# A change to a kernel

A Trainium2 kernel in raw Bass. Each change is traced through the code before it is run; then its result is given, and at the end why.

## The inputs

From the reference program:

~~~python
D_MODEL = 1024
BATCH = 1
SEQ = 256
DEPTH = 2
CHUNK = 64
N_A_LAYERS = DEPTH // 2
N_B_LAYERS = DEPTH - N_A_LAYERS
HEAD_DIM = 64
N_HEADS_A = D_MODEL // HEAD_DIM
N_HEADS_B = D_MODEL // HEAD_DIM
N_KV_HEADS_B = 4
GROUP_B = N_HEADS_B // N_KV_HEADS_B
WINDOW = 128
WINDOW_CHUNKS = WINDOW // CHUNK
Q_BLOCK = 128
D_FF = 2816
RMS_EPS = 1e-6
MACARON_WEIGHT = 0.5
N_NORMS = 6
kernel_name = "yoco_fox_swa_sink_macaron"
_drawn_inputs = setup_inputs
def setup_inputs(seed: int = 0) -> dict:
    key = jax.random.key(seed)
    ks = jax.random.split(key, 16)
    D, F = D_MODEL, D_FF
    hd_a = N_HEADS_A * HEAD_DIM
    hd_b = N_HEADS_B * HEAD_DIM
    kv_b = N_KV_HEADS_B * HEAD_DIM
    nrm = lambda k, shape, fan_in: jax.random.normal(k, shape, jnp.float32) * fan_in ** -0.5
    return {
        "x": jax.random.normal(ks[0], (BATCH, SEQ, D), jnp.float32),
        "ffn_w_gate": nrm(ks[1], (DEPTH, 2, D, F), D),
        "ffn_w_up": nrm(ks[2], (DEPTH, 2, D, F), D),
        "ffn_w_down": nrm(ks[3], (DEPTH, 2, F, D), F),
        "norm_g": 1.0 + 0.05 * jax.random.normal(ks[4], (DEPTH, N_NORMS, D), jnp.float32),
        "a_w_in": nrm(ks[5], (N_A_LAYERS, D, 3 * hd_a + N_HEADS_A), D),
        "a_b_f": jax.random.uniform(ks[6], (N_A_LAYERS, N_HEADS_A), jnp.float32, 1.0, 6.0),
        "a_w_o": nrm(ks[7], (N_A_LAYERS, hd_a, D), hd_a),
        "kv_norm_g": 1.0 + 0.05 * jax.random.normal(ks[8], (D,), jnp.float32),
        "b_w_kv": nrm(ks[9], (D, 2 * kv_b), D),
        "b_w_q": nrm(ks[10], (N_B_LAYERS, D, hd_b), D),
        "b_sinks": 0.5 * jax.random.normal(ks[11], (N_B_LAYERS, N_HEADS_B), jnp.float32),
        "b_w_o": nrm(ks[12], (N_B_LAYERS, hd_b, D), hd_b),
    }
def setup_inputs(seed=0):
    import zlib
    import numpy as np
    out = dict(_drawn_inputs(seed))
    spreads = {}
    factors = {}
    for name, (base, spread) in spreads.items():
        noise = np.random.default_rng([zlib.crc32(name.encode()), seed]).standard_normal(out[name].shape)
        drawn = base * np.exp(spread * noise) if base else spread * noise
        out[name] = __import__('jax').numpy.asarray(drawn.astype(out[name].dtype))
    for name, factor in factors.items():
        out[name] = (out[name] * factor).astype(out[name].dtype)
    return out
~~~

## The kernel

This version passes the check below. Parts that the changes do not touch are left out, as marked.

~~~python
from contextlib import ExitStack
import numpy as np
import concourse.bass as bass
from concourse import mybir
F32 = mybir.dt.float32
F32R = mybir.dt.float32r
ALU = mybir.AluOpType
ACT = mybir.ActivationFunctionType
AX = mybir.AxisListType
P = 128
NB = 2
D = 1024
DC = D // P
F = 2816
FC = 256
STEPS = F // FC
DH = 64
H = D // DH
PAIRS = H // 2
KVH = 4
COLS = 512
RING = 3
DMAS = 2
EPS = 1e-6
SEG = 3 * P
MASKED = -1.0e38
FAR = 1.0e38
GAINS = 3
GU = (0, 1)
HT = 2
Y = 4
SC = (0, 1)
PTB = (2, 3)
OT = 4
CB = 6
V0_BANKS = (2, 3)
FIRST_ROWS = (5, 6)
Q1_BANKS = (7, 6)
ROWS = (5, 7)
def constants():
    k, s = np.arange(P)[:, None], np.arange(P)[None, :]
    ident = np.eye(P)
    tri = k <= s
    diag = np.where(s <= k, 0.0, MASKED)
    causal = np.concatenate([diag, np.zeros((P, P)), diag], 1)
    q0, q1, keys = k, k + P, np.arange(2 * P)[None, :]
    def band(q, key):
        near = (key // 64 <= q // 64) & (key // 64 >= q // 64 - 1)
        return np.where(near, np.abs(q - key), FAR)
    dist = np.concatenate([band(q0, keys[:, :P]), band(q1, keys)], 1)
    return np.concatenate([ident, tri, np.ones((P, P)), causal, dist], 1).astype(np.float32)
def trunk(nc, x_in, w_gate, w_up, w_down, norm_g, a_w_in, a_b_f, a_w_o, kv_norm_g, b_w_kv, b_w_q,
          b_sinks, b_w_o, tables, out):
    ctx = ExitStack()
    with ctx:
        def sb(name, shape, dt=F32):
            return ctx.enter_context(nc.sbuf_tensor(name, shape, dt))
        def sem(name):
            return ctx.enter_context(nc.semaphore(name))
# ... lines 60 to 71 left out
        ht_last_lo = sb("ht_last_lo", [P, 2, NB * P], F32R)
        zeros = sb("zeros", [P, COLS], F32R)
        rows = sb("rows", [P, NB, COLS])
        silu = rows[:, 0, :].rearrange("p (t f) -> p t f", t=NB)
# ... lines 76 to 81 left out
        decay = sb("decay", [P, 2, SEG])
        table = sb("table", [P, 3 * P + 2 * SEG])
        ident, tri, ones = table[:, 0:P], table[:, P:2 * P], table[:, 2 * P:3 * P]
        tri_ones = table[:, P:3 * P]
        causal, dist = table[:, 3 * P:3 * P + SEG], table[:, 3 * P + SEG:]
        wf_raw = sb("wf_raw", [P, DC, H])
        wf_hi = sb("wf_hi", [P, DC, P], F32R)
        wf_lo = sb("wf_lo", [P, DC, P], F32R)
        f_rows = sb("f_rows", [H, NB * P])
        fz = sb("fz", [P, 4, NB, H])
        logf = sb("logf", [P, NB, H])
        c_tok = sb("c_tok", [P, NB, H])
        c_t = sb("c_t", [H, NB * P])
        bf = sb("bf", [P, H])
        sinks = sb("sinks", [P, H])
        half_power = sb("half_power", [P, 1])
        unread = sb("unread", [P, 8])
        ss_y = sb("ss_y", [P, NB, 2])
        ss_x = sb("ss_x", [P, NB])
        r_y = sb("r_y", [P, NB])
        r_x = sb("r_x", [P, NB])
        r_tmp = sb("r_tmp", [P, 2, NB])
        mx = sb("mx", [P, 2, 2, NB])
        neg_mx = sb("neg_mx", [P, 2, 2, NB])
        sums = sb("sums", [P, 2, 2, NB])
# ... lines 107 to 109 left out
        ps = ctx.enter_context(nc.psum_tensor("ps", [P, 8, 512], F32))
        raw_landed = [sem(f"raw_landed{i}") for i in range(RING)]
        hi_ready, lo_ready, unit_used = sem("hi_ready"), sem("lo_ready"), sem("unit_used")
        hi_half_ready, lo_half_ready = sem("hi_half_ready"), sem("lo_half_ready")
        x_landed = [sem(f"x_landed{t}") for t in range(NB)]
        gain_landed = [sem(f"gain_landed{i}") for i in range(GAINS)]
        ident_landed, table_landed, small_landed = sem("ident_landed"), sem("table_landed"), sem("small_landed")
        out_done = sem("out_done")
        zeros_ready, wf_hi_ready, wf_ready = sem("zeros_ready"), sem("wf_hi_ready"), sem("wf_ready")
        pool_step, dve_step, act_step = sem("pool_step"), sem("dve_step"), sem("act_step")
        sq_y_ready, r_y_ready, sq_x_ready, r_x_ready = (sem("sq_y_ready"), sem("r_y_ready"), sem("sq_x_ready"),
                                                        sem("r_x_ready"))
        x_ready, xg_ready, xt_raw = sem("x_ready"), sem("xg_ready"), sem("xt_raw")
        xt_hi_ready, xt_ready = sem("xt_hi_ready"), sem("xt_ready")
        gu0_ready, silu_ready, hid_ready, ht_raw = (sem("gu0_ready"), sem("silu_ready"), sem("hid_ready"),
                                                    sem("ht_raw"))
        ht_hi_ready, ht_ready, y0_ready = sem("ht_hi_ready"), sem("ht_ready"), sem("y0_ready")
        f_raw, f_rows_ready, f_t_raw, fz_ready, fe_ready = (sem("f_raw"), sem("f_rows_ready"), sem("f_t_raw"),
                                                            sem("fz_ready"), sem("fe_ready"))
        logf_ready, c_raw, c_ready = sem("logf_ready"), sem("c_raw"), sem("c_ready")
        rows_act, rows_dve, rows_t = sem("rows_act"), sem("rows_dve"), sem("rows_t")
        heads_act, heads_dve = sem("heads_act"), sem("heads_dve")
        cb_raw, decay_ready, sc_raw, logits_done = (sem("cb_raw"), sem("decay_ready"), sem("sc_raw"),
                                                    sem("logits_done"))
        neg_mx_ready, exp_ready, probs_ready = sem("neg_mx_ready"), sem("exp_ready"), sem("probs_ready")
        pt_raw, pt_ready, ot_raw, ot_hi_ready, ot_ready = (sem("pt_raw"), sem("pt_ready"), sem("ot_raw"),
                                                           sem("ot_hi_ready"), sem("ot_ready"))
        N_FFN, N_FOX, N_KV, N_SWA = 3 * STEPS, 16, 2, 8
        U_FFN0 = 0
        U_FOX = U_FFN0 + N_FFN
        U_FFN1 = U_FOX + N_FOX
        U_KV = U_FFN1 + N_FFN
        U_FFN2 = U_KV + N_KV
        U_SWA = U_FFN2 + N_FFN
        U_FFN3 = U_SWA + N_SWA
        U_FFN = [U_FFN0, U_FFN1, U_FFN2, U_FFN3]
        QK = [0, 4, 6, 10]
        V = [2, 8]
        F_OUT, S_OUT = 12, 4
        ROW_ORDER = ["qk0", "v0", "qk1", "qk2", "v1", "qk3", "kv", "q0", "q1"]
        TURN_ORDER = ["qk0", "qk1", "qk2", "qk3", "kv", "q0", "q1"]
        FFN_PREP = [0, 2, 4, 6]
        P_FOX, P_KV, P_SWA = 1, 3, 5
        VERSION = [0, 1, 2, 3, 3, 4, 5]
        GAIN_ROWS = [(0, 0), (0, 1), (0, 2), (0, 3), (0, 4), (0, 5), None, (1, 0), (1, 1), (1, 2), (1, 3), (1, 4),
                     (1, 5)]
        PRE = [0, 2, 4, 6, 7, 9, 11]
        POST = [1, 3, 5, 8, 10, 12]
        BOUNDARY = {1: 0, 2: 1, 3: 2, 5: 3, 6: 4}
        SUBLAYERS = len(POST)
        WEIGHT = [4.0, 1.0, 4.0, 4.0, 1.0, 4.0]
        QS = 2 * NB
        def made(order, name):
            return order.index(name) + 1
        def ot_bank(pair):
            last = pair % PAIRS - (PAIRS - 2)
            return OT if last < 0 else SC[last]
        def turn_banks(name):
            return PTB if name == "q0" else ROWS
        def looped(i):
            return not isinstance(i, int)
# ... lines 171 to 173 left out
            def load_gain(m):
                before = m - GAINS
                if before >= 0 and before in PRE:
                    sp.wait_ge(xg_ready, QS * (PRE.index(before) + 1))
                elif before >= 0:
                    sp.wait_ge(x_ready, QS * (POST.index(before) + 1))
                row = GAIN_ROWS[m]
                src = kv_norm_g if row is None else norm_g[row[0], row[1]]
                sp.dma_start(gains[:, m % GAINS, :], src.partition_broadcast(P)).then_inc(gain_landed[m % GAINS], 16)
            def load(u, pieces, i=0):
                if u >= RING or looped(i):
                    sp.wait_ge(lo_ready, u - RING + 1 + 3 * i)
                for dst, src in pieces:
                    sp.dma_start(dst, src).then_inc(raw_landed[u % RING], 16)
            def columns(u, w, cols, half):
                width = COLS // len(cols)
                load(u, [(w_raw[:, u % RING, :, n * width:(n + 1) * width],
                          w[half * 4 * P:(half + 1) * 4 * P, col:col + width].rearrange("(k p) n -> p k n", p=P))
                         for n, col in enumerate(cols)])
            def gate_up(u, l, j, half, step, i=0):
                rws = slice(half * 4 * P, (half + 1) * 4 * P)
                cols = bass.ds(step * FC, FC)
                load(u, [(w_raw[:, u % RING, :, n * FC:(n + 1) * FC],
                          w[l, j, rws, cols].rearrange("(k p) f -> p k f", p=P))
                         for n, w in enumerate((w_gate, w_up))], i)
            def down(u, l, j, step, i=0):
                load(u, [(w_raw[:, u % RING, 2 * n:2 * n + 2, :].rearrange("p a b -> p (a b)"),
                          w_down[l, j, bass.ds(step * FC + n * P, P), :]) for n in range(2)], i)
            def load_x(t):
                sp.dma_start(x[:, t, :], x_in[0, t * P:(t + 1) * P, :]).then_inc(x_landed[t], 16)
            def ffn(f, next_gains):
                l, j, u = f // 2, f % 2, U_FFN[f]
                gate_up(u, l, j, 0, 0)
                if f == 0:
                    load_x(1)
                gate_up(u + 1, l, j, 1, 0)
                gate_up(u + 2, l, j, 0, 1)
                gate_up(u + 3, l, j, 1, 1)
                down(u + 4, l, j, 0)
                for m in next_gains:
                    load_gain(m)
                with sp.Fori(1, STEPS - 1) as i:
                    gate_up(u + 2, l, j, 0, i + 1, i)
                    gate_up(u + 3, l, j, 1, i + 1, i)
                    down(u + 4, l, j, i, i)
                down(u + 32, l, j, STEPS - 1)
            def output_projection(u, w):
                for n in range(4):
                    col = COLS * (1 - n % 2)
                    columns(u + n, w, [col, col + COLS // 2], n // 2)
# ... lines 224 to 252 left out
        def _(pool):
            steps = [0]
            def chained(ins):
                steps[0] += 1
                ins.then_inc(pool_step, 1)
                pool.wait_ge(pool_step, steps[0])
            def reciprocal_rms(sums_of, dst, ready, n):
                t = n % NB
                chained(sums_of(r_tmp[:, n % 2, t:t + 1]))
                nc.gpsimd.tensor_tensor(dst[:, t:t + 1], r_tmp[:, n % 2, t:t + 1], half_power[:, :],
                                        ALU.pow).then_inc(ready, 1)
            def rms_y(b, t):
                pool.wait_ge(sq_y_ready, QS * b + 2 * t + 2)
                reciprocal_rms(lambda dst: nc.gpsimd.tensor_scalar(dst, ss_y[:, t, 0:1], ss_y[:, t, 1:2],
                                                                   WEIGHT[b] * EPS, ALU.add, ALU.add),
                               r_y, r_y_ready, NB * b + t)
            def rms_x(version, t):
                pool.wait_ge(sq_x_ready, NB * version + t + 1)
                reciprocal_rms(lambda dst: nc.gpsimd.tensor_scalar(dst, ss_x[:, t:t + 1], 1.0 / D, EPS, ALU.mult,
                                                                   ALU.add),
                               r_x, r_x_ready, NB * version + t)
            chained(nc.gpsimd.memset(half_power[:, :], -0.5))
            nc.gpsimd.memset(zeros[:, :].bitcast(F32), 0.0).then_inc(zeros_ready, 1)
            nc.gpsimd.memset(wf_hi[:, :, :].bitcast(F32), 0.0).then_inc(zeros_ready, 1)
            nc.gpsimd.memset(wf_lo[:, :, :].bitcast(F32), 0.0).then_inc(zeros_ready, 1)
            for v in range(SUBLAYERS + 1):
                for t in range(NB if v else 0):
# ... lines 280 to 283 left out
        def _(act):
            act.dma_start(table[:, 0:P], tables[:, 0:P]).then_inc(ident_landed, 16)
            tables_loaded = [0]
            def load_table(func):
                n = tables_loaded[0]
                tables_loaded[0] += 1
                nc.scalar.activation(unread[:, n:n + 1], half_power[:, :], func)
            def split(u, i=0):
                act.wait_ge(raw_landed[u % RING], DMAS * 16 * (u // RING + 1) + DMAS * 16 * i)
                if u >= RING or looped(i):
                    act.wait_ge(unit_used, u - RING + 1 + 3 * i)
                nc.scalar.activation(w_hi[:, u % RING], w_raw[:, u % RING], ACT.Copy).then_inc(hi_ready, 1)
            def split_in_halves(u):
                act.wait_ge(raw_landed[u], DMAS * 16)
                nc.scalar.activation(w_hi[:, u, 0:2], w_raw[:, u, 0:2], ACT.Copy).then_inc(hi_half_ready, 1)
                nc.scalar.activation(w_hi[:, u, 2:4], w_raw[:, u, 2:4], ACT.Copy).then_inc(hi_ready, 1)
            squared = []
            def square(src, dst, ready, value, scale=1.0):
                if squared:
                    act.wait_ge(*squared[-1])
                squared.append((ready, value))
                nc.scalar.activation(squares[:, 0:src.shape[-1]], src, ACT.Square, scale=scale,
                                     accum_out=dst).then_inc(ready, 1)
            def square_y(b, t, half):
                square(ps[:, Y + 2 * t + half, :], ss_y[:, t, half:half + 1], sq_y_ready,
                       QS * b + 2 * t + half + 1, scale=float(np.sqrt(WEIGHT[b] / D)))
            def square_x(version):
                for t in range(NB):
                    if version == 0:
                        act.wait_ge(x_landed[t], 16)
                    else:
                        act.wait_ge(x_ready, QS * (version - 1) + 2 * t + 2)
                    square(x[:, t, :], ss_x[:, t:t + 1], sq_x_ready, NB * version + t + 1)
            def xt_part(k, t, half):
                n = 2 * t + half
                act.wait_ge(xt_raw, QS * k + n + 1)
                nc.scalar.activation(xt_hi[:, k % 2, 4 * half:4 * half + 4, t * P:(t + 1) * P],
                                     ps[:, n, :].rearrange("p (c t) -> p c t", t=P),
                                     ACT.Copy).then_inc(xt_hi_ready, 1)
            def boundary(b, last_unit, k):
                act.wait_ge(y0_ready, b + 1)
                square_y(b, 0, 0)
                square_y(b, 0, 1)
                if k is not None:
                    split(last_unit + 2)
                    xt_part(k, 0, 0)
                act.wait_ge(unit_used, last_unit + 1)
                square_y(b, 1, 0)
                if k is not None:
                    xt_part(k, 0, 1)
                square_y(b, 1, 1)
                if k is not None:
                    split(last_unit + 3)
                    xt_part(k, 1, 0)
                    xt_part(k, 1, 1)
                    square_x(VERSION[k])
            def silu_step(f, u, n, i=0, first=False):
                for t in range(NB):
                    if t == 0:
                        act.wait_ge(gu0_ready, n + 1 + i)
                    else:
                        act.wait_ge(unit_used, u + 1 + 3 * i)
                    if first:
                        act.wait_ge(r_x_ready, NB * VERSION[FFN_PREP[f]] + t + 1)
                    if n > 0 or looped(i):
                        act.wait_ge(hid_ready, NB * (n + i) - NB + t + 1)
                    nc.scalar.activation(silu[:, t, :], ps[:, GU[t], 0:FC], ACT.Silu,
                                         scale=r_x[:, t:t + 1]).then_inc(silu_ready, 1)
            def ht_part(n, i=0, dst=ht_hi):
                act.wait_ge(ht_raw, n + 1 + i)
                nc.scalar.activation(dst[:, :, :], ps[:, HT, :].rearrange("p (c t) -> p c t", c=2),
                                     ACT.Copy).then_inc(ht_hi_ready, 1)
            def ffn(f):
                u, n = U_FFN[f], STEPS * f
                silu_step(f, u + 1, n, first=True)
                split(u + 3)
                ht_part(n)
                split(u + 4)
                with act.Fori(1, STEPS - 1) as i:
                    split(u + 2, i)
                    silu_step(f, u, n, i)
                    split(u + 3, i)
                    ht_part(n, i)
                    split(u + 4, i)
                split(u + 32)
                silu_step(f, u + 30, n + STEPS - 1)
                if f < 3:
                    split(u + 33)
                ht_part(n + STEPS - 1, dst=ht_last_hi)
            def rows_out(last_unit, dst, bank=ROWS[0]):
                act.wait_ge(unit_used, last_unit + 1)
                act.wait_ge(r_x_ready, NB * VERSION[P_FOX if last_unit < U_FFN1 else P_SWA] + NB)
                nc.scalar.activation(dst, ps[:, bank, :], ACT.Copy, scale=r_x[:, 0:1]).then_inc(rows_act, 1)
            def heads_out(name, dst, scale):
                act.wait_ge(rows_t, made(TURN_ORDER, name))
                nc.scalar.activation(dst, ps[:, turn_banks(name)[0], :].rearrange("p (c t) -> p c t", c=2), ACT.Copy,
                                     scale=scale).then_inc(heads_act, 1)
            def exps(pair):
                b, s, windowed = pair % 2, pair % 3, pair >= PAIRS
                act.wait_ge(neg_mx_ready, pair + 1)
                for j in range(2):
                    for t, cols in enumerate((slice(0, P), slice(P, SEG))):
                        last = nc.scalar.activation(probs[:, s, j, cols], probs[:, s, j, cols], ACT.Exp,
                                                    bias=neg_mx[:, b, j, t:t + 1], accum_out=sums[:, b, j, t:t + 1])
                if windowed:
                    last = nc.scalar.activation(sink_e[:, b], sink_d[:, b], ACT.Exp)
                last.then_inc(exp_ready, 1)
            def probs_t_out(pair):
                act.wait_ge(pt_raw, pair + 1)
                if pair >= 2:
                    act.wait_ge(ot_raw, pair - 1)
                for j in range(2):
                    last = nc.scalar.activation(probs_t[:, pair % 2, j, :], ps[:, PTB[j], 0:SEG], ACT.Copy)
                last.then_inc(pt_ready, 1)
            def ot_part(pair):
                act.wait_ge(ot_raw, pair + 1)
                nc.scalar.activation(xt_hi[:, 0, pair % PAIRS, :], ps[:, ot_bank(pair), 0:NB * P], ACT.Copy)\
                  .then_inc(ot_hi_ready, 1)
            def qk_rows_out(g):
                rows_out(U_FOX + QK[g] + 1, rows[:, 0, :], bank=(ROWS if g else FIRST_ROWS)[0])
            def q_out(g):
                heads_out(f"qk{g}", q_t[:, 2 * g:2 * g + 2, :], DH ** -0.5)
# ... lines 406 to 412 left out
            split_in_halves(1)
            square_x(0)
            split(2)
            act.dma_start(table[:, P:], tables[:, P:]).then_inc(table_landed, 16)
            act.dma_start(wf_raw[:, :, :], a_w_in[0, :, 3 * D:3 * D + H].rearrange("(k p) h -> p k h", p=P))\
               .then_inc(small_landed, 16)
            act.dma_start(bf[:, :], a_b_f[0].partition_broadcast(P)).then_inc(small_landed, 16)
            act.dma_start(sinks[:, :], b_sinks[0].partition_broadcast(P)).then_inc(small_landed, 16)
            ffn(0)
            U = U_FOX
            act.wait_ge(small_landed, 48)
            act.wait_ge(zeros_ready, 3)
            nc.scalar.activation(wf_hi[:, :, 0:H], wf_raw[:, :, :], ACT.Copy).then_inc(wf_hi_ready, 1)
            boundary(0, U - 1, P_FOX)
            qk_rows_out(0)
            split(U + 3)
            act.wait_ge(f_raw, 1)
            nc.scalar.activation(f_rows[:, :], ps[0:H, 0, 0:NB * P], ACT.Copy).then_inc(f_rows_ready, 1)
            q_out(0)
            split(U + 4)
            act.wait_ge(fz_ready, 1)
            nc.scalar.activation(fz[:, 2], fz[:, 1], ACT.Exp).then_inc(act_step, 1)
            act.wait_ge(act_step, 1)
            nc.scalar.activation(fz[:, 3], fz[:, 2], ACT.Ln, bias=1.0).then_inc(fe_ready, 1)
            split(U + 5)
            act.wait_ge(c_raw, 1)
            nc.scalar.activation(c_t[:, :], ps[0:H, 1, 0:NB * P], ACT.Copy)
            nc.scalar.activation(c_tok[:, :, :], ps[:, 1, NB * P:NB * P + NB * H].rearrange("p (t h) -> p t h", h=H),
                                 ACT.Copy).then_inc(c_ready, 1)
            load_table(ACT.Exp)
            rows_out(U + V[0] + 1, v_rows[:, 0, 0:COLS], bank=V0_BANKS[0])
            split(U + 6)
            exps(0)
            probs_t_out(0)
            split(U + 7)
            exps(1)
            qk_rows_out(1)
            ot_part(0)
            q_out(1)
# ... lines 452 to 505 left out
            U = U_SWA
# ... lines 507 to 536 left out
        def _(dve):
            steps = [0]
            def chained(ins):
                steps[0] += 1
                ins.then_inc(dve_step, 1)
                dve.wait_ge(dve_step, steps[0])
            def split(u, i=0):
                dve.wait_ge(hi_ready, u + 1 + 3 * i)
                nc.vector.tensor_tensor(w_lo[:, u % RING], w_raw[:, u % RING], w_hi[:, u % RING].bitcast(F32),
                                        ALU.subtract).then_inc(lo_ready, 1)
            def split_half(u, n):
                part = (slice(None), u % RING, slice(2 * n, 2 * n + 2))
                if n == 0 and u < 2:
                    dve.wait_ge(hi_half_ready, u + 1)
                else:
                    dve.wait_ge(hi_ready, u + 1)
                nc.vector.tensor_tensor(w_lo[part], w_raw[part], w_hi[part].bitcast(F32),
                                        ALU.subtract).then_inc(lo_ready if n else lo_half_ready, 1)
            def gain(m, half):
                dve.wait_ge(gain_landed[m % GAINS], 16 * (m // GAINS + 1))
                return gains[:, m % GAINS, half * COLS:(half + 1) * COLS]
            def pregain(k, t, half):
                cols = slice(half * COLS, (half + 1) * COLS)
                nc.vector.tensor_tensor(xg[:, t, cols], x[:, t, cols], gain(PRE[k], half), ALU.mult)\
                  .then_inc(xg_ready, 1)
            def output_times_gain(b, t, half):
                dve.wait_ge(sq_y_ready, QS * b + 2 * t + half + 1)
                steps[0] += 1
                nc.vector.tensor_tensor(xg[:, t, half * COLS:(half + 1) * COLS], ps[:, Y + 2 * t + half, :],
                                        gain(POST[b], half), ALU.mult).then_inc(dve_step, 1)
                return steps[0]
            def residual(b, t, half, step):
                cols = slice(half * COLS, (half + 1) * COLS)
                dve.wait_ge(r_y_ready, NB * b + t + 1)
                dve.wait_ge(dve_step, step)
                nc.vector.scalar_tensor_tensor(out=x[:, t, cols], in0=xg[:, t, cols], scalar=r_y[:, t:t + 1],
                                               in1=x[:, t, cols], op0=ALU.mult, op1=ALU.add).then_inc(x_ready, 1)
            def next_gain(b, k, t, half):
                dve.wait_ge(x_ready, QS * b + 2 * t + half + 1)
                pregain(k, t, half)
            def xt_part(k, t, half):
                n = 2 * t + half
                dve.wait_ge(xt_hi_ready, QS * k + n + 1)
                cols = (slice(None), k % 2, slice(4 * half, 4 * half + 4), slice(t * P, (t + 1) * P))
                nc.vector.tensor_tensor(xt_lo[cols], ps[:, n, :].rearrange("p (c t) -> p c t", t=P),
                                        xt_hi[cols].bitcast(F32), ALU.subtract).then_inc(xt_ready, 1)
            def boundary(b, last_unit, k):
                scaled = [output_times_gain(b, 0, half) for half in range(2)]
                for half in range(2):
                    residual(b, 0, half, scaled[half])
                    next_gain(b, k, 0, half)
                xt_part(k, 0, 0)
                scaled = [output_times_gain(b, 1, 0)]
                xt_part(k, 0, 1)
                split_half(last_unit + 2, 0)
                residual(b, 1, 0, scaled[0])
                next_gain(b, k, 1, 0)
                split_half(last_unit + 2, 1)
                xt_part(k, 1, 0)
                scaled.append(output_times_gain(b, 1, 1))
                residual(b, 1, 1, scaled[1])
                next_gain(b, k, 1, 1)
                xt_part(k, 1, 1)
            def hid_step(n, i=0):
                for t in range(NB):
                    dve.wait_ge(silu_ready, NB * n + t + 1 + NB * i)
                    if n > 0 or looped(i):
                        dve.wait_ge(ht_raw, n + i)
                    nc.vector.scalar_tensor_tensor(out=hid[:, t, :], in0=ps[:, GU[t], FC:2 * FC],
                                                   scalar=r_x[:, t:t + 1], in1=silu[:, t, :], op0=ALU.mult,
                                                   op1=ALU.mult).then_inc(hid_ready, 1)
            def ht_part(n, i=0, hi=ht_hi, lo=ht_lo):
                dve.wait_ge(ht_hi_ready, n + 1 + i)
                nc.vector.tensor_tensor(lo[:, :, :], ps[:, HT, :].rearrange("p (c t) -> p c t", c=2),
                                        hi[:, :, :].bitcast(F32), ALU.subtract).then_inc(ht_ready, 1)
            def ffn(f):
                u, n = U_FFN[f], STEPS * f
                hid_step(n)
                split(u + 3)
                ht_part(n)
                split(u + 4)
                with dve.Fori(1, STEPS - 1) as i:
                    split(u + 2, i)
                    hid_step(n, i)
                    split(u + 3, i)
                    ht_part(n, i)
                    split(u + 4, i)
                split(u + 32)
                hid_step(n + STEPS - 1)
                ht_part(n + STEPS - 1, hi=ht_last_hi, lo=ht_last_lo)
                if f < 3:
                    split(u + 33)
            def rows_out(last_unit, dst, bank=ROWS[1]):
                dve.wait_ge(unit_used, last_unit + 1)
                dve.wait_ge(r_x_ready, NB * VERSION[P_FOX if last_unit < U_FFN1 else P_SWA] + NB)
                nc.vector.tensor_scalar(dst, ps[:, bank, :], r_x[:, 1:2], None, ALU.mult).then_inc(rows_dve, 1)
            def heads_out(name, dst, scale):
                dve.wait_ge(rows_t, made(TURN_ORDER, name))
                nc.vector.tensor_scalar(dst, ps[:, turn_banks(name)[1], :].rearrange("p (c t) -> p c t", c=2), scale, None,
                                        ALU.mult).then_inc(heads_dve, 1)
            def logits(pair):
                p, b, s, windowed = pair % PAIRS, pair % 2, pair % 3, pair >= PAIRS
                if not windowed:
                    dve.wait_ge(cb_raw, p + 1)
                    spread = ps[:, CB, :].rearrange("p (h s) -> p h s", h=2)
                    for cols, src in ((slice(0, P), slice(0, P)), (slice(P, SEG), slice(0, 2 * P))):
                        width = cols.stop - cols.start
                        last = nc.vector.scalar_tensor_tensor(
                            out=decay[:, :, cols], in0=spread[:, :, src], scalar=-1.0,
                            in1=causal[:, cols].unsqueeze(1).to_broadcast([P, 2, width]), op0=ALU.mult, op1=ALU.add)
                    last.then_inc(decay_ready, 1)
                    dve.wait_ge(decay_ready, p + 1)
                dve.wait_ge(sc_raw, pair + 1)
                if pair >= 3:
                    dve.wait_ge(pt_raw, pair - 2)
                for j in range(2):
                    h = 2 * p + j
                    if windowed:
                        slope = float(np.float32(2.0) ** np.float32(-8.0 * (h + 1) / H))
                        last = nc.vector.scalar_tensor_tensor(out=probs[:, s, j, :], in0=dist, scalar=-slope,
                                                              in1=ps[:, SC[j], 0:SEG], op0=ALU.mult, op1=ALU.add)
                    else:
                        for t, cols in enumerate((slice(0, P), slice(P, SEG))):
                            last = nc.vector.scalar_tensor_tensor(
                                out=probs[:, s, j, cols], in0=ps[:, SC[j], cols], scalar=c_tok[:, t, h:h + 1],
                                in1=decay[:, j, cols], op0=ALU.add, op1=ALU.add)
                last.then_inc(logits_done, 1)
                dve.wait_ge(logits_done, pair + 1)
                nc.vector.reduce_max(mx[:, b, :, 0], probs[:, s, :, 0:P], AX.X)
                chained(nc.vector.reduce_max(mx[:, b, :, 1], probs[:, s, :, P:SEG], AX.X))
                if windowed:
                    sink = sinks[:, 2 * p:2 * p + 2].unsqueeze(2).to_broadcast([P, 2, NB])
                    chained(nc.vector.tensor_tensor(mx[:, b], mx[:, b], sink, ALU.max))
                    nc.vector.tensor_tensor(sink_d[:, b], sink, mx[:, b], ALU.subtract)
                nc.vector.tensor_scalar(neg_mx[:, b], mx[:, b], -1.0, None, ALU.mult).then_inc(neg_mx_ready, 1)
            def normalise(pair):
                b, s = pair % 2, pair % 3
                dve.wait_ge(exp_ready, pair + 1)
                if pair >= PAIRS:
                    chained(nc.vector.tensor_tensor(sums[:, b], sums[:, b], sink_e[:, b], ALU.add))
                chained(nc.vector.reciprocal(recip[:, b], sums[:, b]))
                for j in range(2):
                    for t, cols in enumerate((slice(0, P), slice(P, SEG))):
                        last = nc.vector.tensor_scalar(probs[:, s, j, cols], probs[:, s, j, cols],
                                                       recip[:, b, j, t:t + 1], None, ALU.mult)
                last.then_inc(probs_ready, 1)
            def ot_part(pair):
                dve.wait_ge(ot_hi_ready, pair + 1)
                nc.vector.tensor_tensor(xt_lo[:, 0, pair % PAIRS, :], ps[:, ot_bank(pair), 0:NB * P],
                                        xt_hi[:, 0, pair % PAIRS, :].bitcast(F32), ALU.subtract).then_inc(ot_ready, 1)
            def qk_rows_out(g):
                rows_out(U_FOX + QK[g] + 1, rows[:, 1, :], bank=(ROWS if g else FIRST_ROWS)[1])
            def k_out(g):
                heads_out(f"qk{g}", k_t[:, 2 * g:2 * g + 2, :], 1.0)
# ... lines 691 to 705 left out
            U = U_FOX
            dve.wait_ge(wf_hi_ready, 1)
            dve.wait_ge(table_landed, 16)
            nc.vector.tensor_tensor(wf_lo[:, :, 0:H], wf_raw[:, :, :], wf_hi[:, :, 0:H].bitcast(F32),
                                    ALU.subtract).then_inc(wf_ready, 1)
            boundary(0, U - 1, P_FOX)
            split(U + 2)
# ... lines 713 to 716 left out
            f_tok = ps[:, 1, 0:NB * H].rearrange("p (t h) -> p t h", h=H)
            for t in range(NB):
                last = nc.vector.scalar_tensor_tensor(out=fz[:, 0, t, :], in0=f_tok[:, t, :], scalar=r_x[:, t:t + 1],
                                                      in1=bf[:, :], op0=ALU.mult, op1=ALU.add)
            chained(last)
            chained(nc.vector.scalar_tensor_tensor(out=fz[:, 1], in0=fz[:, 0], scalar=-1.0, in1=fz[:, 0],
                                                   op0=ALU.mult, op1=ALU.min))
            nc.vector.tensor_scalar(fz[:, 0], fz[:, 0], 0.0, None, ALU.min).then_inc(fz_ready, 1)
            split(U + 4)
            dve.wait_ge(fe_ready, 1)
            nc.vector.tensor_tensor(logf[:, :, :], fz[:, 0], fz[:, 3], ALU.subtract).then_inc(logf_ready, 1)
            split(U + 5)
            rows_out(U + V[0] + 1, v_rows[:, 1, 0:COLS], bank=V0_BANKS[1])
            logits(0)
            split(U + 6)
            normalise(0)
            logits(1)
            split(U + 7)
            qk_rows_out(1)
            normalise(1)
            ot_part(0)
            k_out(1)
            logits(2)
            split(U + 8)
            normalise(2)
# ... lines 742 to 798 left out
            U = U_SWA
# ... lines 800 to 837 left out
        def _(pe):
            def transpose_x(k, t, half):
                pe.wait_ge(xg_ready, QS * k + 2 * t + half + 1)
                for c in range(4):
                    last = nc.tensor.transpose(ps[:, 2 * t + half, c * P:(c + 1) * P],
                                               xg[:, t, (4 * half + c) * P:(4 * half + c + 1) * P], ident)
                last.then_inc(xt_raw, 1)
            def half_unit(u, t, parity, half, bank, chunks=range(4)):
                slot = u % RING
                for k in chunks:
                    left = (slice(None), parity, 4 * half + k, slice(t * P, (t + 1) * P))
                    start, stop = half == 0 and k == 0, half == 1 and k == 3
                    nc.tensor.matmul(ps[:, bank, :], xt_hi[left], w_hi[:, slot, k, :], start=start, stop=False)
                    nc.tensor.matmul(ps[:, bank, :], xt_hi[left], w_lo[:, slot, k, :], start=False, stop=False)
                    last = nc.tensor.matmul(ps[:, bank, :], xt_lo[left], w_hi[:, slot, k, :], start=False, stop=stop)
                return last
            def unit(u, parity, half, banks, block0_done=None, i=0):
                pe.wait_ge(lo_ready, u + 1 + 3 * i)
                last = half_unit(u, 0, parity, half, banks[0])
                if block0_done is not None:
                    last.then_inc(block0_done, 1)
                half_unit(u, 1, parity, half, banks[1]).then_inc(unit_used, 1)
# ... lines 860 to 871 left out
            def block1_of_first_unit(k, u, parity, bank):
                pe.wait_ge(xt_ready, QS * k + 3)
                half_unit(u, 1, parity, 0, bank, range(2))
                if k > 0:
                    transpose_x(k, 1, 1)
                half_unit(u, 1, parity, 0, bank, range(2, 4)).then_inc(unit_used, 1)
            def first_units(k, u, parity, banks, block0_done=None):
                if k > 0:
                    last = block0_of_first_units(k, u, parity, banks[0])
                else:
                    for t in range(NB):
                        for half in range(2):
                            transpose_x(k, t, half)
                    pe.wait_ge(xt_ready, 2)
                    for half in range(2):
                        pe.wait_ge(lo_half_ready, half + 1)
                        half_unit(u + half, 0, parity, half, banks[0], range(2))
                        pe.wait_ge(lo_ready, u + half + 1)
                        last = half_unit(u + half, 0, parity, half, banks[0], range(2, 4))
                if block0_done is not None:
                    last.then_inc(block0_done, 1)
                block1_of_first_unit(k, u, parity, banks[1])
                pe.wait_ge(xt_ready, QS * k + 4)
                half_unit(u + 1, 1, parity, 1, banks[1]).then_inc(unit_used, 1)
            def keys_values_and_first_units(u):
                k = P_KV
# ... lines 898 to 905 left out
                half_unit(u, 0, 0, 0, GU[0])
                pe.wait_ge(xt_ready, QS * (k + 1) + 2)
                pe.wait_ge(lo_ready, u + 2)
                half_unit(u + 1, 0, 0, 1, GU[0], range(2))
                transpose_x(k + 1, 1, 0)
                transpose_x(k + 1, 1, 1)
                half_unit(u + 1, 0, 0, 1, GU[0], range(2, 4)).then_inc(gu0_ready, 1)
                for half in range(2):
                    pe.wait_ge(xt_ready, QS * (k + 1) + half + 3)
                    half_unit(u + half, 1, 0, half, GU[1]).then_inc(unit_used, 1)
                turn("kv")
                heads_done("kv")
            def clear_y():
                for bank in range(Y, Y + 4):
                    nc.tensor.matmul(ps[:, bank, :], zeros[:, 0:P], zeros[:, :], start=True, stop=False,
                                     skip_group_check=True)
            def transpose_h(n, i=0):
                for t in range(NB):
                    pe.wait_ge(hid_ready, NB * n + t + 1 + NB * i)
                    for c in range(2):
                        last = nc.tensor.transpose(ps[:, HT, (2 * c + t) * P:(2 * c + t + 1) * P],
                                                   hid[:, t, c * P:(c + 1) * P], ident)
                last.then_inc(ht_raw, 1)
            def down_part(u, t, c, hi=ht_hi, lo=ht_lo, stop=False):
                slot, tokens = u % RING, slice(t * P, (t + 1) * P)
                for left, w in ((hi, w_hi), (hi, w_lo), (lo, w_hi)):
                    for half in range(2):
                        last = nc.tensor.matmul(ps[:, Y + 2 * t + half, :], left[:, c, tokens],
                                                w[:, slot, 2 * c + half, :], start=False,
                                                stop=stop and left is lo, skip_group_check=True)
                return last
            def down(u, n, i=0):
                pe.wait_ge(ht_ready, n + 1 + i)
                pe.wait_ge(lo_ready, u + 1 + 3 * i)
                for t in range(NB):
                    for c in range(2):
                        last = down_part(u, t, c)
                last.then_inc(unit_used, 1)
            def ffn(f):
                u, n, k = U_FFN[f], STEPS * f, FFN_PREP[f]
                if k == P_KV + 1:
                    keys_values_and_first_units(u)
                else:
                    first_units(k, u, 0, GU, block0_done=gu0_ready)
                clear_y()
                with pe.Fori(0, STEPS - 2) as i:
                    transpose_h(n, i)
                    unit(u + 2, 0, 0, GU, i=i)
                    unit(u + 3, 0, 1, GU, block0_done=gu0_ready, i=i)
                    down(u + 4, n, i=i)
                n += STEPS - 2
                transpose_h(n)
                unit(u + 29, 0, 0, GU)
                unit(u + 30, 0, 1, GU, block0_done=gu0_ready)
                pe.wait_ge(ht_ready, n + 1)
                pe.wait_ge(lo_ready, u + 32)
                down_part(u + 31, 0, 0)
                down_part(u + 31, 0, 1)
                transpose_h(n + 1)
                down_part(u + 31, 1, 0)
                pe.wait_ge(ht_ready, n + 2)
                pe.wait_ge(lo_ready, u + 33)
                down_part(u + 32, 0, 0, ht_last_hi, ht_last_lo)
                down_part(u + 32, 0, 1, ht_last_hi, ht_last_lo, stop=True).then_inc(y0_ready, 1)
                down_part(u + 31, 1, 1).then_inc(unit_used, 1)
                down_part(u + 32, 1, 0, ht_last_hi, ht_last_lo)
                down_part(u + 32, 1, 1, ht_last_hi, ht_last_lo, stop=True).then_inc(unit_used, 1)
            def rows_done(name):
                pe.wait_ge(rows_act, made(ROW_ORDER, name))
                pe.wait_ge(rows_dve, made(ROW_ORDER, name))
            def heads_done(name):
                pe.wait_ge(heads_act, made(TURN_ORDER, name))
                pe.wait_ge(heads_dve, made(TURN_ORDER, name))
            def turn(name):
                rows_done(name)
                for c in range(4):
                    for t in range(NB):
                        at = ((c % 2) * 2 + t) * P
                        last = nc.tensor.transpose(ps[:, turn_banks(name)[c // 2], at:at + P], rows[:, t, c * P:(c + 1) * P],
                                                   ident)
                last.then_inc(rows_t, 1)
            def forget_gates():
                pe.wait_ge(wf_ready, 1)
                for c in range(DC):
                    for left, right in ((wf_hi, xt_hi), (wf_hi, xt_lo), (wf_lo, xt_hi)):
                        last = nc.tensor.matmul(ps[:, 0, 0:NB * P], left[:, c, :], right[:, P_FOX % 2, c, :],
                                                start=c == 0 and left is wf_hi and right is xt_hi,
                                                stop=c == DC - 1 and left is wf_lo)
                last.then_inc(f_raw, 1)
            def forget_tokens():
                pe.wait_ge(f_rows_ready, 1)
                for t in range(NB):
                    last = nc.tensor.transpose(ps[:, 1, t * H:(t + 1) * H], f_rows[:, t * P:(t + 1) * P],
                                               ident[0:H, 0:H])
                last.then_inc(f_t_raw, 1)
            def forget_sums():
                pe.wait_ge(logf_ready, 1)
                nc.tensor.matmul(ps[0:H, 1, 0:NB * P], logf[:, 0, :], tri_ones, start=True, stop=False)
                nc.tensor.matmul(ps[0:H, 1, P:NB * P], logf[:, 1, :], tri, start=False, stop=True)
                c = ps[:, 1, NB * P:NB * P + NB * H]
                nc.tensor.matmul(c[:, 0:H], tri, logf[:, 0, :], start=True, stop=True)
                nc.tensor.matmul(c[:, H:2 * H], ones, logf[:, 0, :], start=True, stop=False)
                nc.tensor.matmul(c[:, H:2 * H], tri, logf[:, 1, :], start=False, stop=True).then_inc(c_raw, 1)
            def scores(pair):
                p, windowed = pair % PAIRS, pair >= PAIRS
                if not windowed:
                    if p:
                        pe.wait_ge(decay_ready, p)
                    for j in range(2):
                        h = 2 * p + j
                        last = nc.tensor.matmul(ps[:, CB, j * NB * P:(j + 1) * NB * P],
                                                ident[0:H, h:h + 1].to_broadcast([H, P]), c_t[:, :], start=True,
                                                stop=True)
                    last.then_inc(cb_raw, 1)
                if pair == PAIRS + 4:
                    heads_done("q1")
                if pair:
                    pe.wait_ge(logits_done, pair)
                for j in range(2):
                    heads = slice(j * DH, (j + 1) * DH)
                    keys = k_t[heads, p // 2 if windowed else p, :]
                    nc.tensor.matmul(ps[:, SC[j], 0:P], q_t[heads, p, 0:P], keys[:, 0:P], start=True, stop=True)
                    last = nc.tensor.matmul(ps[:, SC[j], P:SEG], q_t[heads, p, P:NB * P], keys, start=True, stop=True)
                last.then_inc(sc_raw, 1)
            def transpose_probs(pair):
                pe.wait_ge(probs_ready, pair + 1)
                if pair:
                    pe.wait_ge(pt_ready, pair)
                for j in range(2):
                    for n in range(3):
                        last = nc.tensor.transpose(ps[:, PTB[j], n * P:(n + 1) * P],
                                                   probs[:, pair % 3, j, n * P:(n + 1) * P], ident)
                last.then_inc(pt_raw, 1)
            def values(pair):
# ... lines 1040 to 1045 left out
                for j in range(2):
# ... lines 1047 to 1049 left out
                    pt = probs_t[:, pair % 2, j, :]
                    nc.tensor.matmul(o, v[:, 0, :], pt[:, 0:2 * P], start=True, stop=False)
                    last = nc.tensor.matmul(o[:, P:2 * P], v[:, 1, :], pt[:, 2 * P:SEG], start=False, stop=True)
                last.then_inc(ot_raw, 1)
            def out_part(u, n, t, pairs_done, chunks=range(4)):
                pe.wait_ge(lo_ready, u + n + 1)
                last = PAIRS - 2 if n == 1 and t == 0 else 4 * (n // 2) + chunks[-1] + 1
                pe.wait_ge(ot_ready, pairs_done + last)
                return half_unit(u + n, t, 0, n // 2, Y + 2 * t + 1 - n % 2, chunks)
            def output_rest(u, pairs_done, done=0):
                out_part(u, 2, 0, pairs_done, range(done, 3))
                values(pairs_done + PAIRS - 1)
                out_part(u, 3, 0, pairs_done, range(3))
                out_part(u, 2, 0, pairs_done, range(3, 4))
                out_part(u, 3, 0, pairs_done, range(3, 4)).then_inc(y0_ready, 1)
                out_part(u, 2, 1, pairs_done, range(done, 4)).then_inc(unit_used, 1)
                out_part(u, 3, 1, pairs_done).then_inc(unit_used, 1)
            pe.wait_ge(ident_landed, 16)
            pe.wait_ge(zeros_ready, 3)
            ffn(0)
            pe.wait_ge(table_landed, 16)
            U = U_FOX
            first_units(P_FOX, U + QK[0], 1, FIRST_ROWS)
            forget_gates()
            turn("qk0")
            forget_tokens()
            unit(U + V[0], 1, 0, V0_BANKS)
            forget_sums()
            unit(U + V[0] + 1, 1, 1, V0_BANKS)
            pe.wait_ge(c_ready, 1)
            heads_done("qk0")
            scores(0)
            unit(U + QK[1], 1, 0, ROWS)
            scores(1)
            rows_done("v0")
            transpose_probs(0)
            unit(U + QK[1] + 1, 1, 1, ROWS)
            values(0)
            turn("qk1")
            transpose_probs(1)
            heads_done("qk1")
            scores(2)
            unit(U + QK[2], 1, 0, ROWS)
# ... lines 1093 to 1128 left out
            U = U_SWA
# ... lines 1130 to 1168 left out
_INS = ["x", "ffn_w_gate", "ffn_w_up", "ffn_w_down", "norm_g", "a_w_in", "a_b_f", "a_w_o", "kv_norm_g", "b_w_kv",
        "b_w_q", "b_sinks", "b_w_o"]
_OUTS = [((1, NB * P, D), "float32")]
def kernel(**inputs):
# ... lines 1173 to 1178 left out
    for name in [*_INS, "tables"]:
        a = _np.ascontiguousarray(constants() if name == "tables" else inputs[name])
        arrays[f"in_{name}_dram"] = a
        args.append(nc.dram_tensor(f"in_{name}_dram", a.shape, _mybir.dt.from_np(a.dtype), kind="ExternalInput").ap())
    for i, (shape, dtype) in enumerate(_OUTS):
        dt = _mybir.dt.from_np(_np.dtype(dtype))
        args.append(nc.dram_tensor(f"out_{i}_dram", shape, dt, kind="ExternalOutput").ap())
# ... lines 1186 to 1189 left out
~~~

## The check

Each version is built for the chip and then run in the instruction-level simulator with its race detector on. The run must end, and the outputs must be finite and agree with the reference within bounds. A version can fail by a data race, a semaphore race, a deadlock, NaN or inf, wrong values, a read of memory that it has not written, or a refusal by the build. The simulator fills memory that was never written with NaN and refuses most reads of bytes that still belong to an earlier tile.

## Change 1, to the kernel above

~~~diff
--- before.py
+++ after.py
@@ -91,7 +91,9 @@
         fz = sb("fz", [P, 4, NB, H])
         logf = sb("logf", [P, NB, H])
         c_tok = sb("c_tok", [P, NB, H])
-        c_t = sb("c_t", [H, NB * P])
+        c_hi = sb("c_hi", [H, NB * P], F32R)
+        c_lo = sb("c_lo", [H, NB * P], F32R)
+        pick = sb("pick", [H, H], F32R)
         bf = sb("bf", [P, H])
         sinks = sb("sinks", [P, H])
         half_power = sb("half_power", [P, 1])
@@ -124,6 +126,7 @@
         gu0_ready, silu_ready, hid_ready, ht_raw = (sem("gu0_ready"), sem("silu_ready"), sem("hid_ready"),
                                                     sem("ht_raw"))
         ht_hi_ready, ht_ready, y0_ready = sem("ht_hi_ready"), sem("ht_ready"), sem("y0_ready")
+        c_hi_ready, c_lo_ready = sem("c_hi_ready"), sem("c_lo_ready")
         f_raw, f_rows_ready, f_t_raw, fz_ready, fe_ready = (sem("f_raw"), sem("f_rows_ready"), sem("f_t_raw"),
                                                             sem("fz_ready"), sem("fe_ready"))
         logf_ready, c_raw, c_ready = sem("logf_ready"), sem("c_raw"), sem("c_ready")
@@ -422,6 +425,7 @@
             U = U_FOX
             act.wait_ge(small_landed, 48)
             act.wait_ge(zeros_ready, 3)
+            nc.scalar.activation(pick[:, :], ident[0:H, 0:H], ACT.Copy)
             nc.scalar.activation(wf_hi[:, :, 0:H], wf_raw[:, :, :], ACT.Copy).then_inc(wf_hi_ready, 1)
             boundary(0, U - 1, P_FOX)
             qk_rows_out(0)
@@ -436,7 +440,7 @@
             nc.scalar.activation(fz[:, 3], fz[:, 2], ACT.Ln, bias=1.0).then_inc(fe_ready, 1)
             split(U + 5)
             act.wait_ge(c_raw, 1)
-            nc.scalar.activation(c_t[:, :], ps[0:H, 1, 0:NB * P], ACT.Copy)
+            nc.scalar.activation(c_hi[:, :], ps[0:H, 1, 0:NB * P], ACT.Copy).then_inc(c_hi_ready, 1)
             nc.scalar.activation(c_tok[:, :, :], ps[:, 1, NB * P:NB * P + NB * H].rearrange("p (t h) -> p t h", h=H),
                                  ACT.Copy).then_inc(c_ready, 1)
             load_table(ACT.Exp)
@@ -726,6 +730,9 @@
             dve.wait_ge(fe_ready, 1)
             nc.vector.tensor_tensor(logf[:, :, :], fz[:, 0], fz[:, 3], ALU.subtract).then_inc(logf_ready, 1)
             split(U + 5)
+            dve.wait_ge(c_hi_ready, 1)
+            nc.vector.tensor_tensor(c_lo[:, :], ps[0:H, 1, 0:NB * P], c_hi[:, :].bitcast(F32),
+                                    ALU.subtract).then_inc(c_lo_ready, 1)
             rows_out(U + V[0] + 1, v_rows[:, 1, 0:COLS], bank=V0_BANKS[1])
             logits(0)
             split(U + 6)
@@ -882,6 +889,8 @@
                     for t in range(NB):
                         for half in range(2):
                             transpose_x(k, t, half)
+                        if t == 0:
+                            keep_clock(6)
                     pe.wait_ge(xt_ready, 2)
                     for half in range(2):
                         pe.wait_ge(lo_half_ready, half + 1)
@@ -915,6 +924,9 @@
                     half_unit(u + half, 1, 0, half, GU[1]).then_inc(unit_used, 1)
                 turn("kv")
                 heads_done("kv")
+            def keep_clock(matmuls):
+                for _ in range(matmuls):
+                    nc.tensor.matmul(ps[:, Y, :], zeros[:, 0:P], zeros[:, :], start=True, stop=True)
             def clear_y():
                 for bank in range(Y, Y + 4):
                     nc.tensor.matmul(ps[:, bank, :], zeros[:, 0:P], zeros[:, :], start=True, stop=False,
@@ -1013,9 +1025,10 @@
                         pe.wait_ge(decay_ready, p)
                     for j in range(2):
                         h = 2 * p + j
-                        last = nc.tensor.matmul(ps[:, CB, j * NB * P:(j + 1) * NB * P],
-                                                ident[0:H, h:h + 1].to_broadcast([H, P]), c_t[:, :], start=True,
-                                                stop=True)
+                        for part in (c_hi, c_lo):
+                            last = nc.tensor.matmul(ps[:, CB, j * NB * P:(j + 1) * NB * P],
+                                                    pick[:, h:h + 1].to_broadcast([H, P]), part[:, :],
+                                                    start=part is c_hi, stop=part is c_lo)
                     last.then_inc(cb_raw, 1)
                 if pair == PAIRS + 4:
                     heads_done("q1")
@@ -1064,8 +1077,9 @@
                 out_part(u, 3, 0, pairs_done, range(3, 4)).then_inc(y0_ready, 1)
                 out_part(u, 2, 1, pairs_done, range(done, 4)).then_inc(unit_used, 1)
                 out_part(u, 3, 1, pairs_done).then_inc(unit_used, 1)
+            pe.wait_ge(zeros_ready, 1)
+            keep_clock(10)
             pe.wait_ge(ident_landed, 16)
-            pe.wait_ge(zeros_ready, 3)
             ffn(0)
             pe.wait_ge(table_landed, 16)
             U = U_FOX
@@ -1077,6 +1091,7 @@
             forget_sums()
             unit(U + V[0] + 1, 1, 1, V0_BANKS)
             pe.wait_ge(c_ready, 1)
+            pe.wait_ge(c_lo_ready, 1)
             heads_done("qk0")
             scores(0)
             unit(U + QK[1], 1, 0, ROWS)
~~~

### Trace

1. Hunks in the diff's order.
 - `c_t` becomes `c_hi` and `c_lo`, both [16, 256] F32R, plus `pick` [16, 16] F32R.
 - Semaphores `c_hi_ready` and `c_lo_ready` are new.
 - ACT writes `pick` from `ident[0:H, 0:H]` before the `wf_hi` copy.
 - ACT writes `c_hi` from PSUM bank 1 and increments `c_hi_ready`. The `c_tok` copy follows.
 - DVE, after `split(U + 5)`, writes `c_lo` from bank 1 minus `c_hi`.
 - `first_units` with k = 0 calls `keep_clock(6)` after the t = 0 transposes.
 - `keep_clock` writes bank Y = 4 from `zeros`.
 - `scores` issues two F32R matmuls per head into bank CB = 6.
 - PE starts with `zeros_ready >= 1` and `keep_clock(10)`, and loses its wait for 3.
 - PE waits `c_lo_ready >= 1` before `scores(0)`.

2. Does ACT read `ident` after it has landed? ACT has no `ident_landed` wait there. ACT has already run `ffn(0)`, whose `silu_step` waits `gu0_ready`. PE increments that after `pe.wait_ge(ident_landed, 16)`. The DMA is therefore ordered before the `pick` read. The second table DMA writes `table[:, P:]`, which is disjoint.

3. Does PE read `pick` after it is written? Its write has no increment of its own. The later ACT instruction `c_tok` increments `c_ready`, and PE waits for it before `scores(0)`. The Trainium skill (ScalarE queue, PSUM page) calls the ACT queue strict FIFO, and a semaphore update attached to an engine instruction fires at completion. `wf_hi`, `c_hi` and many others lie between `pick` and `c_tok`. This closes.

4. Operands of the new matmuls: `pick[:, h:h+1].to_broadcast([H, P])` is [16, 128] and `part` is [16, 256], both F32R and both starting at partition 0. The output is 256 fp32 columns of bank 6. Head j = 0 starts with `c_hi`, which sets the bits of columns 0:256, then `c_lo` adds with start False. Head j = 1 starts afterwards and clears bits only, when the j = 0 sum is complete. The data stay. `pick` holds 0 and 1, so the selected row is `c_hi + c_lo`, the same hi/lo split that the weights use. The values hold.

5. The removed wait for `zeros_ready >= 3`: who now protects `wf_hi` and `wf_lo`? `forget_gates` waits `wf_ready >= 1`. DVE raises it after `wf_hi_ready`, which ACT raises after `act.wait_ge(zeros_ready, 3)`. Both memsets precede the PE reads. For `zeros`, Pool issues the memsets in the order zeros, `wf_hi`, `wf_lo`. The first increment belongs to `zeros`, so a wait for 1 covers the only buffer `keep_clock` reads.

6. Does `keep_clock` disturb another bank? The k = 0 transposes use banks 2t + half, that is 0 to 3. `keep_clock` writes bank 4, start and stop both True. No engine reads bank 4 before `clear_y()` restarts it with start=True. Sixteen matmuls of zero leave nothing behind. The helper is defined inside the PE body before `ffn(0)` is called, so the name resolves.

7. Deadlock around the new waits. ACT `split(U+5)` needs `unit_used >= U+3`, given by `unit(U+2)`. `forget_sums` needs `logf_ready`, which DVE raises before `split(U + 5)`. Then `c_raw` = 1, ACT writes `c_hi`, `c_hi_ready` = 1, DVE writes `c_lo`, `c_lo_ready` = 1, and PE proceeds. PE `unit(U+3)` needs `lo_ready` U+4, raised by DVE's earlier `split`. No cycle exists.

8. Could PE overwrite bank 1 before `c_lo` is read? The unit after `forget_sums` writes banks 2 and 3. `scores(0)` writes SC = banks 0 and 1 only after both `c_ready >= 1` and `c_lo_ready >= 1`. Ordered.

9. Bank 1 between ACT and DVE. ACT issues:
 - `activation(c_hi, ps[0:H, 1, 0:NB * P]).then_inc(c_hi_ready, 1)`
 - `activation(c_tok, ps[:, 1, NB * P:NB * P + NB * H]...).then_inc(c_ready, 1)`

 DVE issues `dve.wait_ge(c_hi_ready, 1)` and reads `ps[0:H, 1, 0:NB * P]`. When `c_hi_ready` reaches 1, `c_hi` is complete but `c_tok` is only starting. Does anything make DVE wait for `c_tok`? `c_ready` is waited on by PE alone, and DVE's next chance is `cb_raw` inside `logits(0)`, after the `c_lo` read. Nothing makes ACT wait for `c_lo_ready` either. So `c_tok` (bank 1, partitions 0-127, columns 256:288) and `c_lo` (bank 1, partitions 0-15, columns 0:256) are unordered. They share bank 1 and quadrant 0.

10. Is a read against a read harmless? The Trainium skill, PSUM page, says it is not: ScalarE read with VectorE read on one bank and quadrant raises `PSUM_COLLISION`, disjoint columns included, and the readers mostly get wrong data. Before the change only ACT read bank 1 at this point. Elsewhere the code keeps the two engines apart. `output_times_gain` waits `sq_y_ready` for exactly the half ACT has squared, and ACT moves on to another bank. `xt_part`, `ht_part` and `ot_part` work likewise.

11. Would timing separate them? DVE enters `split(U + 5)` when ACT finishes its own, about 2048 fp32 elements, near 2.3 µs. ACT then needs only `c_raw` and two short copies. In the likely schedule `c_tok` ends first. If `c_raw` arrives late, DVE is already parked on `c_hi_ready` and its read starts beside `c_tok`. Timing is no ordering; a checker that asks for an ordering edge finds none, while a purely timed one might miss it.

12. Space: growth is 1024 + 64 bytes per partition. Buffer declarations are left out, so the total cannot be formed. The left-out parts of `values` and `kernel` are not guessed at. `normalise` and `logits` use `c_tok` as before.

13. Weighing: waits, values, accumulation and initialisation close. The one open fault is step 9, the unordered ACT and DVE accesses to bank 1, quadrant 0. It depends on the detector treating unordered reads of one bank as a conflict. The forecast is a PSUM bank conflict reported as a race; a pass is the main alternative.

Verdict before the run: it fails with a data race (chance of passing: 42 in 100).

### Result

The version failed with a data race.

~~~text
PsumBankConflict: PSUM bank conflict (core 0): DVE READ(ps) and the earlier Activation READ(ps) both use PSUM bank 1, partitions 0-31, and nothing orders them: the earlier instruction is Activation instruction #105 and engine DVE is only synchronized with Activation instructions through #104.
Prior Instruction I-692 : ACT Activation out=[dt.float32@c_tok_set:[[32, 128], [1, 32]]] in=[dt.float32@ps_set+768:[[4096, 128], [1, 32]], 0, 1, 0] func=ActivationFunctionType.Copy  update:S[c_ready]++1
Current Instruction I-1498 : DVE TensorTensor wait:S[c_hi_ready]>=1 out=[dt.float32r@c_lo_set:[[256, 16], [1, 256]]] in=[dt.float32@ps_set+512:[[4096, 16], [1, 256]], dt.float32@c_hi_set:[[256, 16], [1, 256]]] op=AluOpType.subtract  update:S[c_lo_ready]++1
~~~

## Trying a fix

Step 9 found it: Activation #105, I-692, is the `c_tok` copy, and `c_hi_ready` synchronizes DVE I-1498, the `c_lo` subtraction, only through #104. Both read bank 1, partitions 0-31. DVE needs an edge from `c_tok`; its `c_ready` increment already provides one, without moving either copy.

~~~diff
--- before.py
+++ after.py
@@ -732,4 +732,5 @@
             split(U + 5)
             dve.wait_ge(c_hi_ready, 1)
+            dve.wait_ge(c_ready, 1)
             nc.vector.tensor_tensor(c_lo[:, :], ps[0:H, 1, 0:NB * P], c_hi[:, :].bitcast(F32),
                                     ALU.subtract).then_inc(c_lo_ready, 1)
~~~

The added wait orders the `c_lo` read after both ACT reads of bank 1. ACT raises `c_ready` needing only `c_raw`, so no cycle arises, and PE holds `scores(0)` until `c_lo_ready`. No buffer or semaphore is added and no count changes. What remains is a fault that the first one hid, in the two-part F32R matmuls of `scores` or in the final values; the accumulation order there reads correct, so a pass is likely. Chance of passing: 88 in 100.

The patched version passed the check.

The pass confirms that the pair in bank 1 is ordered and that the check finds no second fault behind it: the two-part F32R matmuls of `scores` and the outputs hold, though the patched version was not run on a chip. The patch cures the fault with no more order than the bank needs. It gives up only the overlap of the `c_lo` read with the `c_tok` copy, and takes back nothing of the change.

## Why change 1 failed

The deciding rule is in the message and on the PSUM page of the Trainium skill: two engines on one bank and quadrant must be ordered, reads included. Before the change ACT alone read bank 1 here, both copies on its own queue; DVE's earlier `f_tok` read was ordered through `logf_ready` and `c_raw`. On a chip, overlapping reads raise `PSUM_COLLISION` and mostly return wrong data. Whether these two would overlap in time is not run.

The trace in hindsight. The forecast was right. Step 9 decided it, naming the very pair; its columns 256:288 and 0:256 agree with the offsets 768 and 512 in the message. Step 10 supplied the rule that two reads also conflict. One clause is false, without bearing on the verdict: step 12 says that `normalise` uses `c_tok`, but the printed `normalise` reads `sums`, `sink_e`, `recip` and `probs`; of those two only `logits` reads `c_tok`. The result settles the doubt of steps 11 and 13: the checker asks for an ordering and treats two reads of one bank as a conflict. In step 7, "DVE's earlier `split`" for unit U+3 rests on left-out lines. The trace named no second fault, and the patched version showed none.

To carry over. When a change adds a second engine's access to a PSUM bank, check that it is ordered, one way or the other, against every access of the first engine to that bank and quadrant, not just against the instruction that made its data; disjoint columns and read-only access do not excuse it.
